# Encoder layer with banded attention, a gated recurrent branch and residual output

A Trainium2 kernel in raw Bass, and a series of changes to it. Each change is traced through the code, then its result is given.

The kernel computes one encoder layer over 256 tokens of width 2048, with a hand-written program for each engine inside one `Block`. Weights stream through four `raw` slots; the scalar engine writes their high part to `w_hi` (all but the first piece, which the vector engine copies), the vector engine the remainder to `w_lo`, and the tensor engine accumulates both products in PSUM. Sixteen early tiles fill banks 4 to 7, then eight groups of ten slots project channels into `ps_proj` and gates into `gate_sums`, with attention and recurrence work issued from `visits` between the products. Branch tiles, gated merges, a transposed `y`, four output column blocks, a root-mean-square normalisation and the residual follow. Counting semaphores such as `hi_ready`, `lo_ready`, `half_used`, `tile_out`, `y_sum` and `block_taken` order the engines and the reuse of the eight banks.

## The inputs

The reference program's inputs, by name, type and shape:

~~~text
x: float32 [1, 256, 2048]
norm_pre_w: float32 [1, 2048]
w_in: float32 [1, 2048, 13312]
b_gate: float32 [1, 4096]
na_rel_bias: float32 [1, 16, 15, 31]
hg_lb_logits: float32 [2, 2, 1024]
hg_norm_w: float32 [1, 1024]
w_branch: float32 [1, 2048, 2048]
w_out: float32 [1, 2048, 2048]
norm_post_w: float32 [1, 2048]
~~~

## The kernel

This version passes the check below. Parts that the changes do not touch are left out, as marked.

~~~python
from contextlib import ExitStack
import concourse.bass as bass
from concourse import mybir
ALU = mybir.AluOpType
ACT = mybir.ActivationFunctionType
AX = mybir.AxisListType
F32 = mybir.dt.float32
F32R = mybir.dt.float32r
U32 = mybir.dt.uint32
P = 128
T = 256
D = 2048
KT = D // P
NG = 8
GRID_W = 64
ROWS = T // GRID_W
HEAD = 64
WIN_C = 16
HALF_W = GRID_W // 2
SQ = 32
BAND = 3 * SQ
SEEN = 5 * SQ
EPS = 1e-6
NEG = -1e30
IN_SLOTS = 10
I_SLOTS = (30, 31)
TAIL = 8
PRE_BLOCKS = 4
N_PRE = 4 * PRE_BLOCKS
M_IN = NG * IN_SLOTS + TAIL
N_IN = N_PRE + M_IN
N_BR = D // P
LAST_BLOCK = 3
RAW = 4
HALVES = 4
SHARED_BLOCKS = ((0, 2), (0, 3), (1, 2))
LEVELS = 8
LOW_LEVELS, HIGH_LEVELS, WIDE_LEVELS = (0, 1, 2, 3, 4), (5, 6), (3, 4, 5, 6)
STRIP = 32
WARM_UP = 8
FIRST_K = 8
VECS = 40
NSLOT_Q, NSLOT_K, NSLOT_G0, NSLOT_F, NSLOT_B, NSLOT_HQ, NSLOT_G1, NSLOT_Z, NSLOT_G2, NSLOT_HZ = range(10)
GATE_SLOTS = (NSLOT_G0, NSLOT_G1, NSLOT_G2)
CHANNEL_SLOTS = (NSLOT_Q, NSLOT_K, NSLOT_F, NSLOT_B, NSLOT_HQ, NSLOT_Z, NSLOT_HZ)
COL_TILE = {NSLOT_Q: 0, NSLOT_K: 8, NSLOT_Z: 24, NSLOT_F: 40, NSLOT_B: 48, NSLOT_HQ: 32, NSLOT_HZ: 64}
V_TILE, I_TILE, GATE_TILE = 16, 56, 72
GATE_BLOCKS = 8
GATE_HOMES = ((16, 18), (20, 22), (24, 26), (0, 2), (4, 6), (8, 10), (28, 12), (14, 30))
HEADS_UNDER = (0, 0, 0, 2, 4, 6, 7, 8)
BIAS_TIMES = {(0, 8): 0, (1, 8): 1, (2, 8): 2, (3, 8): 3, (5, 0): 4, (7, 0): 5, (7, 8): 6}
class Steps:
    def __init__(self, sem, per_group):
        self.sem, self.per_group, self.base, self.k = sem, per_group, 0, 0
    def begin(self, g):
        self.base, self.k = g * self.per_group, 0
    def resume(self, g):
        self.base = g * self.per_group
    def done(self, instruction):
        instruction.then_inc(self.sem, 1)
        self.k += 1
    def settle(self, engine, but=0):
        engine.wait_ge(self.sem, self.base + (self.k - but))
    def end(self):
        assert self.k == self.per_group, (self.k, self.per_group)
def encoder_layer(nc, x_head, x_turned, x_rows, vectors, w_in, band_bias, b_gate, w_branch, w_out, norm_post_w, out):
# ... lines 67 to 69 left out
    with ExitStack() as ctx:
        def sb(name, shape, dt=F32):
            return ctx.enter_context(nc.sbuf_tensor(name, shape, dt))
        def sem(name):
            return ctx.enter_context(nc.semaphore(name))
# ... lines 75 to 113 left out
        nmax, rsum, rinv = small2[:, 46:50], small2[:, 50:54], small2[:, 54:58]
        neg_half = small2[:, 58:59]
        hg_ms, hg_rst = small2[:, 59:61], small2[:, 61:63]
        y_tok = [[hg[:, 4 * b + 2 * t:4 * b + 2 * t + 2, :].rearrange("p a b -> p (a b)") for t in range(2)]
                 for b in range(2)]
        y_other = [hg[:, 8 + 2 * t:10 + 2 * t, :].rearrange("p a b -> p (a b)") for t in range(2)]
        post_w = wide[:, :, :].rearrange("p a b -> p (a b)")
        psum = ctx.enter_context(nc.psum_tensor("psum", [P, 8, 512], F32))
        bank = [psum[:, i, :] for i in range(8)]
        ps_scores = psum[:, 4:6, 0:2 * BAND]
        ps_o, high_slot = (psum[:, 4 + i, 2 * BAND:2 * BAND + T] for i in range(2))
        low_slot = [bank[6][:, 2 * STRIP * i:2 * STRIP * (i + 1)].rearrange("p (a t) -> p a t", a=2) for i in range(6)]
        ps_tr = bank[7]
        far_slot = ps_tr[:, T:2 * T]
        ps_proj = bank[0:2]
        def gate_sums(b):
            return bank[0:2] if b == GATE_BLOCKS - 1 else bank[2:4]
        def branch_sums(c, of):
            return (bank[2:4], bank[4:6], bank[0:2], bank[6:8])[2 * (c % 2) + of]
        def out_sum(c, t):
            return bank[(2 * c + t + 4) % 8]
        def dec_of(level):
            if level in WIDE_LEVELS:
                both = wide[:, level - WIDE_LEVELS[0], :]
                return both[:, 0:T], both[:, T:2 * T]
            if level == LEVELS - 1:
                return f_in, o_sq
            return q_dec[:, level, :], k_dec[:, level, :]
        head = na[:, :, :].rearrange("p a b -> p (a b)")
        norm_w = head[:, 0:KT]
        rstd_rows = ps_proj[0]
        x_hl = branch_hl
        squares = [hg[:, 4 + 4 * t:8 + 4 * t, :].rearrange("p a b -> p (a b)") for t in range(2)]
        turner = hg[:, 12, :].rearrange("p (t c) -> p t c", t=2)
        x_pair = (hg[:, 0:2, :], hg[:, 2:4, :])
        first_landed = [sem(f"first_landed{k}") for k in range(FIRST_K)]
        first_copied = sem("first_copied")
        first_w_hi, first_w_lo = sem("first_w_hi"), sem("first_w_lo")
        raw_landed = [sem(f"raw_landed{i}") for i in range(RAW)]
        hi_ready = sem("hi_ready")
# ... lines 154 to 181 left out
        hg_out, ss_done = sem("hg_out"), sem("ss_done")
        ms_ready, rst_ready, o_scaled, o_turned = (
            sem("ms_ready"), sem("rst_ready"), sem("o_scaled"), sem("o_turned"))
        ob_ready, ob_hi, ob_lo = sem("ob_ready"), sem("ob_hi"), sem("ob_lo")
        hg_step, ob_step, take_step = sem("hg_step"), sem("ob_step"), sem("take_step")
        bias_home = [sem(f"bias_home{b}") for b in range(GATE_BLOCKS)]
        gate_out, gate_ready = sem("gate_out"), sem("gate_ready")
        y_sum, y_turned, y_hi, y_ready, y_step = (
            sem("y_sum"), sem("y_turned"), sem("y_hi"), sem("y_ready"), sem("y_step"))
        tail_landed, block_sq, out_taken = sem("tail_landed"), sem("block_sq"), sem("out_taken")
        fin_step, msq2_ready, rstd2_ready = sem("fin_step"), sem("msq2_ready"), sem("rstd2_ready")
        out_ready, pool_out_ready, out_stored = sem("out_ready"), sem("pool_out_ready"), sem("out_stored")
        scaled = sem("scaled")
        def wait(engine, semaphore, value):
            if isinstance(value, int) and value <= 0:
                return
            engine.wait_ge(semaphore, value)
        def store(engine, t, c):
            engine.dma_start(out[t * P:(t + 1) * P, c * 512:(c + 1) * 512],
                             o_tok[:, t, c * 512:(c + 1) * 512]).then_inc(out_stored, 16)
        def turn(g, s):
            return g * len(CHANNEL_SLOTS) + CHANNEL_SLOTS.index(s)
        def made(g, s):
            return turn(g, s) + 1
        def gate_tile_of(g, s):
            return divmod(g * len(GATE_SLOTS) + (s if g == NG else GATE_SLOTS.index(s)), 4)
        def gate(b, t):
            first = GATE_HOMES[b][t]
            return big[:, first:first + 2, :].rearrange("p a b -> p (a b)")
        def raw_count(n4, r):
            return n4 * 16 + (16 if r > 1 else 0)
        def place(g, s):
            n = g * IN_SLOTS + (N_PRE + s)
            return n, n % RAW, raw_count(n // RAW, n % RAW)
        def early_place(n):
            return n, n % RAW, raw_count(n // RAW, n % RAW)
        def token_tiles(of, c, t):
            first = big[:, 8 * c + of, t * P:(t + 1) * P]
            return bass.AP(first.tensor, first.offset, [list(first.ap[0]), [2 * T, 4], [1, P]])
        def by_columns(ap):
            return ap.rearrange("p (c r) -> p r c", r=ROWS)
        def by_rows(ap):
            return ap.rearrange("p (r c) -> p r c", r=ROWS)
        def turned_square(r, j):
# ... lines 226 to 235 left out
        def x_in(k):
            return head[:, KT + k * T:KT + (k + 1) * T] if k < 2 else x_cols[:, k, :]
        def block_used(c, t):
            if c == LAST_BLOCK:
                return 2 * (N_IN + N_BR + RAW * LAST_BLOCK + RAW // 2) + t + 1
            return 2 * (N_IN + N_BR + RAW * (c + 1))
        def at(ap, i):
            if isinstance(i, int):
                return ap[:, i]
            return ap[:, bass.ds(i, 1)].rearrange("p a b -> p (a b)")
        def block_columns(ap, c):
            return ap[:, 512 * c:512 * (c + 1)] if isinstance(c, int) else ap[:, bass.ds(c * 512, 512)]
        def column(ap, i):
            return ap[:, i:i + 1] if isinstance(i, int) else ap[:, bass.ds(i, 1)]
        def both_tiles(ap, first=0, width=P):
            return bass.AP(ap.tensor, ap.offset + first, [list(ap.ap[0]), [3 * P, 2], [1, width]])
        blk = ctx.enter_context(nc.Block())
        @blk.sync
        def _(sp):
            def load(r, src, n):
                wait(sp, lo_ready, n * 2 - 2 * RAW + 2)
                dst = raw[:, r, :]
                k = src.shape[1]
                sp.dma_start(dst.rearrange("p (k c) -> p k c", k=k), src).then_inc(raw_landed[r], 16)
            def load_bias(g):
                wait(sp, s_taken, g)
                sp.dma_start(bias[:, :, :].rearrange("p a k -> p (a k)"), band_bias[g]).then_inc(bias_landed, 16)
            def time_order(g):
                if g == 0:
                    sp.wait_ge(block_taken, 2 * PRE_BLOCKS)
                wait(sp, hg_out, g - 1)
                for u in range(2):
# ... lines 268 to 272 left out
            def load_gates(g, s):
                n, r, _ = place(g, s)
                b, part_k = gate_tile_of(g, s)
                col = GATE_TILE * P + 512 * b
                load(r, w_in_v[:, 4 * part_k:4 * part_k + 4, col:col + 512], n)
            def group(g):
                for s in range(IN_SLOTS):
                    if s == 1:
                        load_bias(g)
                    if s == 4:
                        time_order(g)
                    n, r, _ = place(g, s)
                    if s in GATE_SLOTS:
                        load_gates(g, s)
                    else:
                        col = g + COL_TILE[s]
                        load(r, w_in_v[:, :, col * P:col * P + P], n)
            def load_cols(i):
                sp.dma_start(x_cols[:, 2 * i:2 * i + 2, :], x_turned[:, 2 * i:2 * i + 2, :]).then_inc(cols_landed[i], 16)
            def early_half(r, h):
                src = w_in_v[:, 4 * r + 2 * h:4 * r + 2 * h + 2, V_TILE * P:V_TILE * P + 512]
                sp.dma_start(raw[:, r, 1024 * h:1024 * (h + 1)].rearrange("p (k c) -> p k c", k=2),
                             src).then_inc(raw_landed[r] if h else half_landed[r - 2], 16)
            def early(n):
                c, r = n // 4, n % 4
                col = (V_TILE if c < 2 else I_TILE) * P + (c % 2) * 512
                src = w_in_v[:, 4 * r:4 * r + 4, col:col + 512]
                load(r, src, n)
            def first_weights(k):
                sp.dma_start(raw[:, k // 4, 512 * (k % 4):512 * (k % 4 + 1)],
                             w_in_v[:, k, V_TILE * P:V_TILE * P + 512]).then_inc(first_landed[k], 16)
# ... lines 304 to 360 left out
            def set_ones(g):
                if g == 0:
                    pool.wait_ge(act_ready, KT // 2)
                wait(pool, dec_ready, g * LEVELS)
                nc.gpsimd.memset(hg[:, 2:4, :], 1.0).then_inc(ones_set, 1)
            def power(g):
                pool.wait_ge(ms_ready, g + 1)
                nc.gpsimd.tensor_tensor(hg_rst, hg_ms, neg_half.to_broadcast([P, 2]), ALU.pow).then_inc(rst_ready, 1)
# ... lines 369 to 373 left out
            def out_power(t):
                pool.wait_ge(msq2_ready, t + 1)
                nc.gpsimd.tensor_tensor(rstd[:, t:t + 1], msq[:, t:t + 1], neg_half, ALU.pow).then_inc(rstd2_ready, 1)
            def add_scaled(i):
                t, c = SHARED_BLOCKS[i]
                pool.wait_ge(scaled, i + 1)
                v = block_columns(o_tok[:, t, :], c)
                nc.gpsimd.tensor_tensor(v, v, block_columns(x_tok[:, t, :], c), ALU.add).then_inc(pool_out_ready, 1)
# ... lines 382 to 387 left out
        def _(act):
# ... lines 389 to 396 left out
            def split_tile(n, r, landed):
                split_hi(n, r, landed, 0)
                split_hi(n, r, landed, 1)
            def split_next(n, n4, r):
                r1, c1 = (r + 1) % RAW, n4 + (r + 1) // RAW
                split_tile(n + 1, r1, raw_count(c1, r1))
            def take_part(n, b):
                act.wait_ge(half_used, n * 2 + 2)
                nc.scalar.activation(part[:, b, :], ps_proj[b][:, T:2 * T], ACT.Copy).then_inc(part_ready, 1)
# ... lines 406 to 412 left out
            def gate_tanh(b):
                for t in range(2):
                    act.wait_ge(gate_out, 2 * b + t + 1)
                    nc.scalar.activation(gate(b, t), gate(b, t), ACT.Tanh, scale=0.5).then_inc(gate_ready, 1)
            def tanh_half(v, g, s, semaphore):
                act.wait_ge(tile_out, made(g, s))
                nc.scalar.activation(v[0], v[1], ACT.Tanh, scale=0.5).then_inc(semaphore, 1)
# ... lines 420 to 441 left out
            def out_square(g):
                act.wait_ge(hg_out, g + 1)
                for i in range(2):
                    nc.scalar.activation(o_sq[:, i * P:(i + 1) * P], ps_tr[:, i * P:(i + 1) * P], ACT.Square,
                                         accum_out=hg_ss[:, i:i + 1]).then_inc(ss_done, 1)
# ... lines 447 to 451 left out
            def hgrn_hi(g):
                act.wait_ge(ob_ready, g + 1)
                nc.scalar.activation(at(branch_hl, g + NG)[:, 0:T], o_h, ACT.Copy).then_inc(ob_hi, 1)
# ... lines 455 to 466 left out
            def group(g, first):
                for s in range(IN_SLOTS):
                    split_tile(*place(g, s + 1))
                    if first and s == 0:
                        take_block(PRE_BLOCKS - 1)
                    if not first:
                        previous(g, s)
                    attention(g, s)
                    if s in CHANNEL_SLOTS:
                        take_part(place(g, s)[0], turn(g, s) % 2)
            def first_split_hi(k):
                act.wait_ge(first_landed[k], 16)
                nc.scalar.activation(w_hi[:, k // 2, 512 * (k % 2):512 * (k % 2) + 512],
                                     raw[:, k // 4, 512 * (k % 4):512 * (k % 4 + 1)],
                                     ACT.Copy).then_inc(hi_ready if k % 2 else first_w_hi, 1)
            def x_hi(k):
                if k < 2:
# ... lines 484 to 488 left out
            def square(t):
                wait(act, ss_ready, 2 * t)
                act.wait_ge(rows_landed[t], 16)
                for side in range(2):
                    nc.scalar.activation(squares[side], x_tok[:, t, side * (D // 2):(side + 1) * (D // 2)], ACT.Square,
                                         accum_out=ssq[:, 2 * side + t:2 * side + t + 1]).then_inc(ss_ready, 1)
            def take_block(c):
# ... lines 496 to 498 left out
                for t in range(2):
                    src = bank[4 + 2 * (c % 2) + t].rearrange("p (g c) -> p g c", g=4)
                    nc.scalar.activation(token_tiles(c // 2, c % 2, t), src, ACT.Copy,
                                         scale=rstd[:, t:t + 1]).then_inc(block_taken, 1)
            def act_hi(i):
                act.wait_ge(xs_ready, i + 1)
                nc.scalar.activation(act_hl[:, 2 * i:2 * i + 2, 0:T], x_pair[i % 2], ACT.Copy).then_inc(act_hi_ready, 1)
            act.dma_start(head[:, 0:KT + T], x_head[:, 0:KT + T]).then_inc(head_landed[0], 16)
            act.dma_start(head[:, KT + T:KT + 2 * T], x_head[:, KT + T:KT + 2 * T]).then_inc(head_landed[1], 16)
# ... lines 508 to 537 left out
                    gate_tanh(GATE_BLOCKS - 2)
                previous(NG, t)
                if t == 6:
                    act.wait_ge(hg_out, NG)
                    gate_bias(GATE_BLOCKS - 1)
            hgrn_hi(NG - 1)
            gate_tanh(GATE_BLOCKS - 1)
            def split_y(c):
                for u in range(2):
                    act.wait_ge(y_turned, 2 * c + u + 1)
                    k = 4 * c + 2 * u
                    nc.scalar.activation(act_hl[:, k:k + 2, 0:T], branch_sums(c, 0)[u].rearrange("p (a t) -> p a t", a=2),
                                         ACT.Copy, scale=0.5).then_inc(y_hi, 1)
            for c in range(4):
                for r in range(RAW):
                    split_next(N_IN + c * RAW + r, N_IN // RAW + c, r)
                    if (c, r) == (0, 1):
                        act.wait_ge(pv_done, NG)
                        act.wait_ge(lvl_taken, NG)
                        act.dma_start(post_w, norm_post_w.partition_broadcast(P)).then_inc(tail_landed, 16)
                    if c and r == 2:
                        split_y(c - 1)
            def block_square(c, t):
                act.wait_ge(half_used, block_used(c, t))
                nc.scalar.activation(hg[:, 2 * t:2 * t + 2, :].rearrange("p a b -> p (a b)"), out_sum(c, t),
                                     ACT.Square, scale=D ** -0.5,
                                     accum_out=column(ssq, c + 4 * t)).then_inc(block_sq, 1)
            for c in range(0, LAST_BLOCK):
                for r in range(RAW):
                    split_next(c * RAW + (N_IN + N_BR + r), c + (N_IN + N_BR) // RAW, r)
                    if c == 0 and r == 1:
                        split_y(3)
                    if c == 0 and 0 < r < 3:
                        act.dma_start(x_tok[:, r - 1, :], x_rows[(r - 1) * P:r * P, :]).then_inc(tail_landed, 16)
                for t in range(2):
                    block_square(c, t)
                act.wait_ge(block_sq, c * 2 + 2)
            for r in range(RAW - 1):
                split_next(LAST_BLOCK * RAW + N_IN + N_BR + r, LAST_BLOCK + (N_IN + N_BR) // RAW, r)
            def scale(i):
                t, c = SHARED_BLOCKS[i]
                act.wait_ge(rstd2_ready, t + 1)
                nc.scalar.activation(block_columns(o_tok[:, t, :], c), out_sum(c, t), ACT.Copy,
                                     scale=rstd[:, t:t + 1]).then_inc(scaled, 1)
            block_square(LAST_BLOCK, 0)
            act.wait_ge(out_taken, 7)
            scale(0)
            scale(1)
            block_square(LAST_BLOCK, 1)
            scale(2)
            act.wait_ge(pool_out_ready, 3)
            store(act, 1, 2)
        @blk.vector
        def _(dve):
            take_s = Steps(take_step, len(LOW_LEVELS) + 3)
            na_s, hg_s, ob_s = Steps(na_step, 3), Steps(hg_step, 2 * 2 + 1 + 2 * (LEVELS - 1)), Steps(ob_step, 1)
            def split_lo(n, r, h):
                dve.wait_ge(hi_ready, n * 2 + h + 1)
                i = (2 * r + h) % HALVES
                nc.vector.tensor_tensor(w_lo[:, i, :], raw[:, r, 1024 * h:1024 * (h + 1)],
                                        w_hi[:, i, :].bitcast(F32), ALU.subtract).then_inc(lo_ready, 1)
            def split_tile(n, r):
                split_lo(n, r, 0)
                split_lo(n, r, 1)
            def split_next(n, r):
                split_tile(n + 1, (r + 1) % RAW)
            def take_tile(g, s, dst):
# ... lines 605 to 607 left out
                if dst is f_in or dst is suf_b or dst is hq:
                    dst, src, prt = by_rows(dst), by_columns(src), by_columns(prt)
                nc.vector.tensor_tensor(dst, src, prt, ALU.add).then_inc(tile_out, 1)
            def take_gates(g, s):
                b, part_k = gate_tile_of(g, s)
                if part_k == 3:
                    dve.wait_ge(half_used, 2 * place(g, s)[0] + 2)
                    dve.wait_ge(bias_home[b], 2 * 16)
                    for t in range(2):
                        nc.vector.tensor_tensor(gate(b, t), gate_sums(b)[t], gate(b, t), ALU.add).then_inc(gate_out, 1)
            def scores_and_max(g):
                dve.wait_ge(s_done, g + 1)
# ... lines 620 to 626 left out
            def normalise(g, near):
# ... lines 628 to 635 left out
                na_s.done(nc.vector.tensor_tensor(v, v, each, ALU.mult))
            def turn_prob(g, squares):
                na_s.settle(dve)
                if g == 0:
# ... lines 640 to 649 left out
            def sides(left, right, half, left_at=0, right_at=None, spread=1):
                start = left.offset + left_at
                step = right.offset + (half if right_at is None else right_at) - start
                return bass.AP(left.tensor, start, [list(left.ap[0]), [2 * half, T // (2 * half)], [step, 2], [spread, half]])
# ... lines 654 to 670 left out
            def take_nearest(g):
                take_s.begin(g)
                dve.wait_ge(lvl_done, g + 1)
                take_s.done(nc.vector.tensor_copy(low[:, :, :], low_slot[1]))
            def take_low(level):
                take_s.settle(dve)
                mask = low_mask[:, level:level + 1, :].bitcast(U32).to_broadcast([P, 2, STRIP])
                take_s.done(nc.vector.copy_predicated(low[:, :, :], mask, low_slot[level + 1 if level else 0]))
            def take_high():
                take_s.done(nc.vector.tensor_copy(both_tiles(scores_t[:, :]), high_slot.rearrange("p (a t) -> p a t", a=2)))
            def take_far():
                take_s.done(nc.vector.tensor_copy(scores_t[:, P:3 * P], far_slot))
# ... lines 683 to 731 left out
            def attention_lo(g):
                dve.wait_ge(oa_hi, g + 1)
                nc.vector.tensor_tensor(at(branch_hl, g)[:, T:2 * T], na_th,
                                        at(branch_hl, g)[:, 0:T].bitcast(F32), ALU.subtract).then_inc(oa_lo, 1)
            def mean_square(g):
                dve.wait_ge(ss_done, g * 2 + 2)
                nc.vector.tensor_scalar(hg_ms, hg_ss, 1.0 / P, EPS, ALU.mult, ALU.add).then_inc(ms_ready, 1)
# ... lines 739 to 748 left out
            def hgrn_lo(g):
                dve.wait_ge(ob_hi, g + 1)
                nc.vector.tensor_tensor(at(branch_hl, g + NG)[:, T:2 * T], o_h,
                                        at(branch_hl, g + NG)[:, 0:T].bitcast(F32), ALU.subtract).then_inc(ob_lo, 1)
# ... lines 753 to 800 left out
            def group(g, first):
                for s in range(IN_SLOTS):
                    split_tile(*place(g, s + 1)[0:2])
                    if not first:
                        previous(g, s)
                    attention(g, s, first)
                    if s == 6 and not first:
                        mean_square(g - 1)
                    if s in GATE_SLOTS:
                        take_gates(g, s)
                    else:
                        take_tile(g, s, tile_dst[s])
# ... lines 813 to 819 left out
            def rstd_set_up():
                dve.wait_ge(ss_ready, 4)
                link(nc.vector.tensor_tensor(ssum, ssq[:, 0:2], ssq[:, 2:4], ALU.add))
                nc.vector.tensor_scalar(msq, ssum, 1.0 / D, EPS, ALU.mult, ALU.add).then_inc(msq_ready, 1)
# ... lines 824 to 837 left out
            def act_lo(i):
                dve.wait_ge(act_hi_ready, i + 1)
                nc.vector.tensor_tensor(act_hl[:, 2 * i:2 * i + 2, T:2 * T], x_pair[i % 2],
                                        act_hl[:, 2 * i:2 * i + 2, 0:T].bitcast(F32), ALU.subtract).then_inc(act_ready, 1)
            def first_split_lo(k):
# ... lines 843 to 847 left out
                nc.vector.tensor_tensor(w_lo[:, k // 2, half], raw[:, k // 4, 512 * (k % 4):512 * (k % 4 + 1)],
                                        w_hi[:, k // 2, half].bitcast(F32),
                                        ALU.subtract).then_inc(lo_ready if k % 2 else first_w_lo, 1)
            dve.wait_ge(first_landed[0], 16)
            nc.vector.tensor_copy(w_hi[:, 0, 0:512], raw[:, 0, 0:512]).then_inc(first_copied, 1)
            for i in range(KT // 2):
                if i:
# ... lines 855 to 863 left out
            for n in range(3, N_PRE):
# ... lines 865 to 876 left out
                if 7 <= n < 15:
                    scale_pair(n - 7)
            dve.wait_ge(low_ready, P // STRIP)
            for g in range(NG):
                group(g, g == 0)
# ... lines 882 to 898 left out
            hgrn_lo(NG - 1)
            def gated(out, b, sums):
                for t in range(2):
                    dve.wait_ge(gate_ready, 2 * b + t + 1)
                    nc.vector.scalar_tensor_tensor(out=out[t], in0=gate(b, t), scalar=1.0, in1=sums[t],
                                                   op0=ALU.add, op1=ALU.mult).then_inc(y_step, 1)
            def merge_first(c):
                dve.wait_ge(half_used, 2 * (N_IN + c * RAW + 2))
                gated(y_tok[c % 2], c, branch_sums(c, 0))
            def merge_second(c):
                dve.wait_ge(half_used, 2 * (N_IN + c * RAW + 4))
                wait(dve, y_sum, 2 * c)
                gated(y_other, c + 4, branch_sums(c, 1))
                for t in range(2):
                    dve.wait_ge(y_step, 4 * c + t + 3)
                    nc.vector.tensor_tensor(y_tok[c % 2][t], y_tok[c % 2][t], y_other[t], ALU.add).then_inc(y_sum, 1)
            def split_y(c):
                for u in range(2):
                    dve.wait_ge(y_hi, 2 * c + u + 1)
                    k = 4 * c + 2 * u
                    nc.vector.scalar_tensor_tensor(out=act_hl[:, k:k + 2, T:2 * T],
                                                   in0=branch_sums(c, 0)[u].rearrange("p (a t) -> p a t", a=2), scalar=0.5,
                                                   in1=act_hl[:, k:k + 2, 0:T].bitcast(F32), op0=ALU.mult,
                                                   op1=ALU.subtract).then_inc(y_ready, 1)
            for c in range(4):
                for r in range(RAW):
                    split_next(N_IN + c * RAW + r, r)
                    if c and r == 0:
                        merge_second(c - 1)
                    if r == 2:
                        merge_first(c)
                        if c:
                            split_y(c - 1)
            def weigh(c, t):
                dve.wait_ge(block_sq, c * 2 + t + 1)
                nc.vector.tensor_tensor(out_sum(c, t), out_sum(c, t),
                                        block_columns(post_w, c), ALU.mult).then_inc(out_taken, 1)
            for c in range(0, LAST_BLOCK):
                for r in range(RAW):
                    split_next(c * RAW + (N_IN + N_BR + r), r)
                    if (c, r) == (0, 0):
                        merge_second(3)
                    if (c, r) == (0, 1):
                        split_y(3)
                dve.wait_ge(tail_landed, 3 * 16)
                for t in range(2):
                    weigh(c, t)
            for r in range(RAW - 1):
                split_next(LAST_BLOCK * RAW + N_IN + N_BR + r, r)
            def out_mean_square(t):
                dve.wait_ge(block_sq, 2 * LAST_BLOCK + t + 1)
                nc.vector.tensor_tensor(msq[:, t:t + 1], ssum[:, t:t + 1], ssq[:, 4 * t + 3:4 * t + 4],
                                        ALU.add).then_inc(msq2_ready, 1)
            def add_residual(t, c):
                nc.vector.scalar_tensor_tensor(out=block_columns(o_tok[:, t, :], c), in0=out_sum(c, t),
                                               scalar=rstd[:, t:t + 1],
                                               in1=block_columns(x_tok[:, t, :], c), op0=ALU.mult,
                                               op1=ALU.add).then_inc(out_ready, 1)
            for t in range(2):
                nc.vector.tensor_reduce(msq[:, t:t + 1], ssq[:, 4 * t:4 * t + 3], AX.X, ALU.add).then_inc(fin_step, 1)
            dve.wait_ge(fin_step, 2)
            nc.vector.tensor_scalar(ssum, msq, EPS, None, ALU.add).then_inc(fin_step, 1)
            dve.wait_ge(fin_step, 3)
            out_mean_square(0)
# ... lines 963 to 975 left out
        def _(pe):
            def project(n, r, sums, between):
                def half(h):
                    return (2 * r + h) % HALVES, [(8 * h + kk, slice(kk * P, (kk + 1) * P)) for kk in range(8)]
                for h in range(2):
                    pe.wait_ge(hi_ready, n * 2 + h + 1)
                    i, blocks = half(h)
                    for k, w in blocks:
                        nc.tensor.matmul(sums[:, :], w_hi[:, i, w], act_hl[:, k, :], start=(k == 0), stop=False,
                                         skip_group_check=True)
                between()
                for h in range(2):
                    pe.wait_ge(lo_ready, n * 2 + h + 1)
                    i, blocks = half(h)
                    for k, w in blocks:
                        ins = nc.tensor.matmul(sums[:, 0:T], w_lo[:, i, w], act_hl[:, k, 0:T], start=False,
                                               stop=(k == KT - 1), skip_group_check=True)
                    ins.then_inc(half_used, 1)
            def token_tile(n, operand, sums, part_k, begin, end, between):
                def product(t, h, kk, lo, weights, start=False, stop=False):
                    k, w = 4 * part_k + 2 * h + kk, slice(kk * 512, (kk + 1) * 512)
                    return nc.tensor.matmul(sums[t][:, :], operand[:, k, lo * T + t * P:lo * T + (t + 1) * P],
                                            weights[:, (2 * n + h) % HALVES, w], start=start, stop=stop)
                for h in range(2):
                    pe.wait_ge(hi_ready, n * 2 + h + 1)
                    for t in range(2):
                        for kk in range(2):
                            product(t, h, kk, 0, w_hi, start=(begin and h == 0 and kk == 0))
                            product(t, h, kk, 1, w_hi)
                between()
                for h in range(2):
                    pe.wait_ge(lo_ready, n * 2 + h + 1)
                    for t in range(2):
                        for kk in range(2):
                            ins = product(t, h, kk, 0, w_lo, stop=(end and h == 1 and kk == 1))
                    ins.then_inc(half_used, 1)
            def gate_tile(g, s, between):
                b, part_k = gate_tile_of(g, s)
                if part_k == 0 and b == GATE_BLOCKS - 1:
                    pe.wait_ge(tile_out, NG * len(CHANNEL_SLOTS))
                elif part_k == 0:
                    wait(pe, gate_out, 2 * b)
                token_tile(place(g, s)[0], act_hl, gate_sums(b), part_k, part_k == 0, part_k == 3, between)
            def warm(count):
                for _ in range(count):
                    nc.tensor.matmul(ps_proj[1][:, 0:P], ones[:, :], ones[:, :], start=True, stop=True)
            def first_products(k):
                w = slice((k % 2) * 512, (k % 2 + 1) * 512)
                def product(t, lo, weights, start=False):
                    cols = slice(lo * T + t * P, lo * T + (t + 1) * P)
                    return nc.tensor.matmul(bank[4 + t], x_hl[:, k, cols], weights[:, k // 2, w], start=start, stop=False)
                pe.wait_ge(xhi_ready, k + 1)
                if k == 0:
                    pe.wait_ge(first_copied, 1)
                else:
                    pe.wait_ge(hi_ready if k % 2 else first_w_hi, k // 2 + k % 2)
                for t in range(2):
                    product(t, 0, w_hi, start=(k == 0))
                pe.wait_ge(xn_ready, k + 1)
                for t in range(2):
                    product(t, 1, w_hi)
                pe.wait_ge(lo_ready if k % 2 else first_w_lo, k // 2 + 1)
                for t in range(2):
                    ins = product(t, 0, w_lo)
                if k % 2:
                    ins.then_inc(half_used, 1)
            def early_tile(n):
                c, r = n // 4, n % 4
                for h in range(2):
                    if c == 0:
                        pe.wait_ge(xn_ready, 4 * r + 2 * h + 2)
                    elif c > 1 and r == 0 and h == 0:
                        pe.wait_ge(block_taken, 2 * (c - 1))
                    i = (2 * r + h) % HALVES
                    def product(t, kk, lo, weights, start=False, stop=False):
                        k, w = 4 * r + 2 * h + kk, slice(kk * 512, (kk + 1) * 512)
                        return nc.tensor.matmul(bank[4 + 2 * (c % 2) + t], x_hl[:, k, lo * T + t * P:lo * T + (t + 1) * P],
                                                weights[:, i, w], start=start, stop=stop)
                    pe.wait_ge(hi_ready, n * 2 + h + 1)
                    for t in range(2):
                        for kk in range(2):
                            product(t, kk, 0, w_hi, start=(r == 0 and h == 0 and kk == 0))
                            product(t, kk, 1, w_hi)
                    pe.wait_ge(lo_ready, n * 2 + h + 1)
                    for t in range(2):
                        for kk in range(2):
                            ins = product(t, kk, 0, w_lo, stop=(r == 3 and h == 1 and kk == 1))
                    ins.then_inc(half_used, 1)
                    if (n, h) == (7, 0):
                        pe.wait_ge(turner_ready, 2)
                        for t in range(2):
                            ins = nc.tensor.matmul(rstd_rows[:, t * P:(t + 1) * P], ones[:, :], turner[:, t, :],
                                                   start=True, stop=True)
                        ins.then_inc(rows_ready, 1)
            def both_scores(g):
                pe.wait_ge(tile_out, made(g, NSLOT_K))
                wait(pe, s_taken, g)
                if g == 0:
                    pe.wait_ge(band_clear, 3)
                    pe.wait_ge(block_taken, 2 * PRE_BLOCKS)
                for u in range(2):
                    for j in range(4):
                        q = SQ * (4 * u + j)
                        for a in range(2):
                            rows = slice(HEAD * a, HEAD * (a + 1))
                            ins = nc.tensor.matmul(ps_scores[SQ * j:SQ * (j + 1), a, u * BAND:(u + 1) * BAND],
                                                   na_q[rows, q:q + SQ], k_wide[rows, q:q + BAND], start=True, stop=True)
                ins.then_inc(s_done, 1)
            def heads_out(g):
                pe.wait_ge(prob_ready, g + 1)
                v_now = big[:, 2 * g, :]
                if g == 0:
                    pe.wait_ge(block_taken, 2 * PRE_BLOCKS)
                wait(pe, oa_ready, g)
                for kt in range(2):
                    seen = 3 * SQ * kt
# ... lines 1092 to 1112 left out
            def near_session(g):
                pe.wait_ge(dec_ready, g * 8 + LEVELS - 1)
                wait(pe, lvl_taken, g)
                low_scores(low_slot[0], key_s, hq)
                for level in LOW_LEVELS:
# ... lines 1118 to 1122 left out
            def far_scores(g):
                pe.wait_ge(dec_ready, g * 8 + LEVELS)
                wait(pe, ob_ready, g)
                q, k = dec_of(LEVELS - 1)
                for i in range(2):
# ... lines 1128 to 1131 left out
            def hgrn_sum(g):
                pe.wait_ge(lvl_taken, g + 1)
                pe.wait_ge(i_landed, (g + 1) * 2 * ROWS * 16)
                i_now = big[:, I_SLOTS[g % 2], :]
                wait(pe, ob_ready, g)
                for t in range(2):
                    for i in range(2):
# ... lines 1139 to 1163 left out
            def group(g):
                for s in range(IN_SLOTS):
                    if s in GATE_SLOTS:
                        gate_tile(g, s, lambda: visits(g, s))
                    else:
                        n, r, _ = place(g, s)
                        wait(pe, tile_out, turn(g, s) - 1)
                        project(n, r, ps_proj[turn(g, s) % 2], lambda: visits(g, s))
            pe.wait_ge(const_step, 1)
            warm(WARM_UP)
            for k in range(FIRST_K):
                first_products(k)
            pe.wait_ge(const_step, 4)
            for n in range(2, N_PRE):
                early_tile(n)
            pe.wait_ge(act_ready, KT // 2)
            for g in range(NG):
                group(g)
            for t in range(TAIL):
                gate_tile(NG, t, lambda: visits(NG, t))
            def turn_y(c):
                pe.wait_ge(y_sum, 2 * c + 2)
                for u in range(2):
                    for kk in range(2):
                        for t in range(2):
                            w = slice((2 * u + kk) * P, (2 * u + kk + 1) * P)
                            ins = nc.tensor.matmul(branch_sums(c, 0)[u][:, kk * T + t * P:kk * T + (t + 1) * P],
                                                   y_tok[c % 2][t][:, w], block[:, 0, :], start=True, stop=True,
                                                   is_transpose=True)
                    ins.then_inc(y_turned, 1)
            def branch_tile(c, r):
                if c == 0 and r == 0:
                    pe.wait_ge(oa_lo, NG)
                    pe.wait_ge(gate_out, 2 * GATE_BLOCKS - 2)
                elif c == 0 and r == 2:
                    pe.wait_ge(ob_lo, NG)
                elif c == 1 and r == 0:
                    pe.wait_ge(gate_out, 2 * GATE_BLOCKS)
                elif c > 1 and r == 0:
                    pe.wait_ge(y_ready, 2 * (c - 1))
                elif c > 1 and r == 2:
                    pe.wait_ge(y_sum, 2 * (c - 1))
                def between():
                    if c and r == 1:
                        turn_y(c - 1)
                token_tile(N_IN + c * RAW + r, branch_hl, branch_sums(c, r // 2), r, r % 2 == 0, r % 2 == 1, between)
            for c in range(4):
                for r in range(RAW):
                    branch_tile(c, r)
            def out_sums(c, t, r, h):
                for kk in range(2):
                    k = 4 * r + 2 * h + kk
                    w, i = slice(kk * 512, (kk + 1) * 512), (2 * r + h) % HALVES
                    hi, lo = act_hl[:, k, t * P:(t + 1) * P], act_hl[:, k, T + t * P:T + (t + 1) * P]
                    o = out_sum(c, t)
                    nc.tensor.matmul(o, hi, w_hi[:, i, w], start=(k == 0), stop=False)
                    nc.tensor.matmul(o, hi, w_lo[:, i, w], start=False, stop=False)
                    ins = nc.tensor.matmul(o, lo, w_hi[:, i, w], start=False, stop=(k == KT - 1))
                return ins
            def column_block(c):
                for r in range(RAW):
                    for h in range(2):
                        pe.wait_ge(lo_ready, c * (2 * RAW) + (2 * (N_IN + N_BR + r) + h + 1))
                        if (c, r, h) == (0, 1, 0):
                            turn_y(3)
                        pe.wait_ge(y_ready, 2 * r + h + 1)
                        if not (c is LAST_BLOCK and r >= RAW // 2):
                            for t in range(2):
# ... lines 1232 to 1252 left out
def by_grid_column(rows):
    return rows.reshape(ROWS, GRID_W, -1).transpose(1, 0, 2).reshape(T, -1)
def kernel(**inputs):
# ... lines 1256 to 1271 left out
    for name, a in laid.items():
        a = _np.ascontiguousarray(a)
        arrays[f"in_{name}"] = a
        args.append(nc.dram_tensor(f"in_{name}", a.shape, mybir.dt.from_np(a.dtype), kind="ExternalInput").ap())
    out = nc.dram_tensor("out_0", (T, D), F32, kind="ExternalOutput").ap()
# ... lines 1277 to 1280 left out
~~~

## The check

Each version is built for the chip and then run in the instruction-level simulator with its race detector on. The run must end, and the outputs must be finite and agree with the reference within bounds. A version can fail by a data race (a PSUM bank conflict among them), a semaphore race, a deadlock, NaN or inf, wrong values, a read of memory that it has not written, or a refusal by the build. The simulator fills memory that was never written with NaN and refuses most reads of bytes that still belong to an earlier tile.

## Change 1, to the kernel above

~~~diff
--- before.py
+++ after.py
@@ -1072,7 +1072,6 @@
                 wait(pe, s_taken, g)
                 if g == 0:
                     pe.wait_ge(band_clear, 3)
-                    pe.wait_ge(block_taken, 2 * PRE_BLOCKS)
                 for u in range(2):
                     for j in range(4):
                         q = SQ * (4 * u + j)
~~~

This change deletes the wait on `block_taken` that `both_scores` makes before the first group's score products. Two things are to be checked: whether `take_block` has finished reading banks 4 and 5 before `both_scores(0)` writes `ps_scores`, and whether the remaining users of banks 6 and 7 in the first group, `low_slot` and `ps_tr`, are still ordered after `take_block(PRE_BLOCKS - 1)`.

`take_block(c)` reads `bank[4 + 2 * (c % 2) + t]`: blocks 0 and 2 in banks 4 and 5, blocks 1 and 3 in banks 6 and 7. `both_scores(0)` still waits for `tile_out` 2, the K tile, n = 17. That sum adds `prt`, copied by `take_part` after `half_used` 36, which `project` posts behind slot 1's `between()`. The scores therefore come in slot 2 or later, where `token_tile` (n = 18) has waited for `hi_ready` 37.

The scalar engine splits tile 18 at s = 1, behind `take_block(PRE_BLOCKS - 1)` at s = 0, and its queue is strict FIFO, as the Trainium skill ("PSUM — Partial Sum Buffer") states. Block 2 was taken earlier: `group` takes only block 3, and the kernel above ends although its scores held the tensor engine for all eight increments.

`near_session(0)` fills bank 6 from `hq` and `far_scores(0)` fills bank 7 from `f_in`, tiles of slots after 2. Both are issued behind `hi_ready` 37, so block 3 has left these banks.

Verdict: it passes the check.

Result: the version passed the check.

## Change 2, to the kernel above

~~~diff
--- before.py
+++ after.py
@@ -1011,10 +1011,12 @@
                     ins.then_inc(half_used, 1)
             def gate_tile(g, s, between):
                 b, part_k = gate_tile_of(g, s)
-                if part_k == 0 and b == GATE_BLOCKS - 1:
+                if part_k == 0 and b == 0:
+                    pe.wait_ge(block_taken, 2 * PRE_BLOCKS)
+                elif part_k == 0 and b == GATE_BLOCKS - 1:
                     pe.wait_ge(tile_out, NG * len(CHANNEL_SLOTS))
                 elif part_k == 0:
-                    wait(pe, gate_out, 2 * b)
+                    pe.wait_ge(gate_out, 2 * b)
                 token_tile(place(g, s)[0], act_hl, gate_sums(b), part_k, part_k == 0, part_k == 3, between)
             def warm(count):
                 for _ in range(count):
@@ -1072,7 +1074,6 @@
                 wait(pe, s_taken, g)
                 if g == 0:
                     pe.wait_ge(band_clear, 3)
-                    pe.wait_ge(block_taken, 2 * PRE_BLOCKS)
                 for u in range(2):
                     for j in range(4):
                         q = SQ * (4 * u + j)
~~~

This change moves the wait for all `block_taken` increments from `both_scores(0)` to the first `gate_tile`, and calls `pe.wait_ge` directly for the later gate blocks. Two things are to be checked: whether that `gate_tile` precedes `both_scores(0)` in the tensor engine's program order, and whether the scalar engine can finish `take_block(PRE_BLOCKS - 1)` without work that the tensor engine issues after the wait.

`gate_tile_of(0, 2)` is `divmod(0, 4)`, that is (0, 0), so the new branch runs once, in slot 2 of group 0, ahead of `token_tile` for n = 18. `both_scores(0)` waits for `tile_out` 2, the K tile, n = 17. Its `take_part` waits for `half_used` 36, and `project` posts that value behind slot 1's `between()`. The scores are thus issued from slot 2's `between()` or later, behind the moved wait. Eight increments are two from each of four `take_block` calls, so banks 4 to 7 have all been read.

On the scalar engine `take_block(PRE_BLOCKS - 1)` stands at s = 0, after the split of tile 17 and ahead of the split of tile 18. It reads the sums of early tiles 12 to 15, and tile 17 reuses the `w_hi` halves of tile 15; the tensor engine issues all of these before slot 2. No circle can close.

For b = 1 to 6 the value `2 * b` is 2 to 12, so `wait` would have issued the same instruction. Block 7 keeps its `tile_out` branch.

Verdict: it passes the check.

Result: the version passed the check.

## Change 3, to the kernel above

~~~diff
--- before.py
+++ after.py
@@ -559,7 +559,7 @@
                         split_y(c - 1)
             def block_square(c, t):
                 act.wait_ge(half_used, block_used(c, t))
-                nc.scalar.activation(hg[:, 2 * t:2 * t + 2, :].rearrange("p a b -> p (a b)"), out_sum(c, t),
+                nc.scalar.activation(hg[:, 2 * t:2 * t + 2, :].rearrange("p a b -> p (a b)"), at(psum, c * 2 + t),
                                      ACT.Square, scale=D ** -0.5,
                                      accum_out=column(ssq, c + 4 * t)).then_inc(block_sq, 1)
             for c in range(0, LAST_BLOCK):
~~~

This change makes `block_square` take its input from `at(psum, c * 2 + t)` in place of `out_sum(c, t)`. Two things are to be checked: whether that expression names the bank into which `out_sums` accumulates block `c` of token tile `t`, and whether the `half_used` wait on `block_used(c, t)` orders the read after every tensor-engine write to the bank it reads.

`out_sums` accumulates into `out_sum(c, t)`, that is `bank[(2 * c + t + 4) % 8]`: banks 4 and 5 for block 0, then 6 and 7, 0 and 1, 2 and 3. `at(psum, c * 2 + t)` names banks 0 and 1, 2 and 3, 4 and 5, 6 and 7, which never agree. Block 0 squares the transposes that `turn_y(3)` left in `branch_sums(3, 0)`, and block 1 those of `turn_y(2)` in `branch_sums(2, 0)`. Blocks 2 and 3 square output blocks 0 and 1 after `weigh` has multiplied them by `post_w`.

The order holds. `block_used(0, t)` is 248, behind `turn_y(3)`, and matmuls complete in program order. The next writes to banks 0 and 1 need `lo_ready` 257, posted behind `weigh(0, t)`, which waits for `block_sq`. The banks of blocks 1 to 3 were last written by the tensor engine in earlier blocks. The reads are race-free and finite.

`ssq` therefore collects foreign sums: output blocks 2 and 3 never enter, and the turned `y` has features, not tokens, on its partitions. `msq` and then `rstd` are wrong for every token, and `add_residual` and `scale` multiply the `out_sum` blocks by `rstd`, so the values are wrong.

Verdict: it gives wrong values.

Result: the version gave wrong values.

~~~text
output 0 (1, 256, 2048): relative error 8.730e-01 (under 2e-2 is asked for); farthest at (0, 70, 151): 6.297145366668701 for 56.85393142700195
~~~
